# A change to a kernel

A Trainium2 kernel in Tile. Each change is traced through the code before it is run; then its result is given, and at the end why.

## The inputs

From the reference program:

~~~python
D_MODEL = 1024
BATCH = 1
SEQ = 512
DEPTH = 2
N_MIXERS = 4
EPS = 1e-6
D_FF = 2816
REL_BUCKETS = 32
REL_MAX_DIST = 2048
REL_HEADS = 8
A_HEADS = 8
A_HEAD_DIM = D_MODEL // A_HEADS
IDX_HEADS = 8
IDX_DIM = 64
TOPK_MAX = 256
Q_BLOCK = 128
A_SPLITS = (D_MODEL, 2 * D_MODEL, 3 * D_MODEL,
            3 * D_MODEL + IDX_HEADS * IDX_DIM,
            3 * D_MODEL + IDX_HEADS * IDX_DIM + IDX_DIM)
A_IN = 3 * D_MODEL + IDX_HEADS * IDX_DIM + IDX_DIM + IDX_HEADS
B_CHUNK = 128
B_HALF = 3 * D_MODEL
B_GROUPS = 8
C_KERNEL = 31
D_PAIRS = ((128, 1), (512, 4), (2048, 16))
D_NGROUPS = len(D_PAIRS)
D_HEADS = 8
D_HEAD_DIM = 64
D_BLOCK = 128
D_SPAN = D_BLOCK * max(dil for _, dil in D_PAIRS)
D_IN = 3 * D_NGROUPS * D_HEADS * D_HEAD_DIM
D_OUT = D_HEADS * D_HEAD_DIM
kernel_name = "hybrid_interleaved_dsa_gmlp_conv_dilated"
_drawn_inputs = setup_inputs
def setup_inputs(seed: int = 0) -> dict:
    key = jax.random.key(seed)
    ks = jax.random.split(key, 32)
    nrm = lambda k, shape, s: jax.random.normal(k, shape, jnp.float32) * s
    nA, nB, nC, nD = n_uses(0), n_uses(1), n_uses(2), n_uses(3)
    D = D_MODEL
    return {
        "x": nrm(ks[0], (BATCH, SEQ, D), 1.0),
        "norm_g": 1.0 + nrm(ks[1], (DEPTH, 3, D), 0.05),
        "final_g": 1.0 + nrm(ks[2], (D,), 0.05),
        "ffn_w_in": nrm(ks[3], (DEPTH, 2, D, 2 * D_FF), D ** -0.5),
        "ffn_w_out": nrm(ks[4], (DEPTH, 2, D_FF, D), D_FF ** -0.5),
        "rel_table": nrm(ks[5], (REL_BUCKETS, REL_HEADS), 0.5),
        "a_w_in": nrm(ks[6], (nA, D, A_IN), D ** -0.5),
        "a_w_out": nrm(ks[7], (nA, D, D), D ** -0.5),
        "b_w_in": nrm(ks[8], (nB, D, 2 * B_HALF), D ** -0.5),
        "b_b_in": nrm(ks[9], (nB, 2 * B_HALF), 0.02),
        "b_ln_g": 1.0 + nrm(ks[10], (nB, B_HALF), 0.05),
        "b_ln_b": nrm(ks[11], (nB, B_HALF), 0.02),
        "b_w_sp": nrm(ks[12], (nB, B_GROUPS, B_CHUNK, B_CHUNK), B_CHUNK ** -0.5),
        "b_b_sp": 1.0 + nrm(ks[13], (nB, B_GROUPS, B_CHUNK), 0.05),
        "b_w_out": nrm(ks[14], (nB, B_HALF, D), B_HALF ** -0.5),
        "c_w_pw1": nrm(ks[15], (nC, D, 2 * D), D ** -0.5),
        "c_b_pw1": nrm(ks[16], (nC, 2 * D), 0.02),
        "c_w_dw": nrm(ks[17], (nC, C_KERNEL, D), C_KERNEL ** -0.5),
        "c_b_dw": nrm(ks[18], (nC, D), 0.02),
        "c_ln_g": 1.0 + nrm(ks[19], (nC, D), 0.05),
        "c_ln_b": nrm(ks[20], (nC, D), 0.02),
        "c_w_pw2": nrm(ks[21], (nC, D, D), D ** -0.5),
        "c_b_pw2": nrm(ks[22], (nC, D), 0.02),
        "d_w_in": nrm(ks[23], (nD, D, D_IN), D ** -0.5),
        "d_w_out": nrm(ks[24], (nD, D_OUT, D), D_OUT ** -0.5),
    }
def setup_inputs(seed=0):
    import zlib
    import numpy as np
    out = dict(_drawn_inputs(seed))
    spreads = {}
    factors = {'b_b_in': 3.843, 'b_ln_g': 3.371, 'b_ln_b': 8.0, 'b_b_sp': 3.186}
    for name, (base, spread) in spreads.items():
        noise = np.random.default_rng([zlib.crc32(name.encode()), seed]).standard_normal(out[name].shape)
        drawn = base * np.exp(spread * noise) if base else spread * noise
        out[name] = __import__('jax').numpy.asarray(drawn.astype(out[name].dtype))
    for name, factor in factors.items():
        out[name] = (out[name] * factor).astype(out[name].dtype)
    return out
~~~

## The kernel

This version passes the check below. Parts that the changes do not touch are left out, as marked.

~~~python
import itertools
import math
from contextlib import ExitStack
import numpy as np
import concourse.bass as bass
import concourse.tile as tile
from concourse import mybir
from concourse.masks import make_identity
from concourse._compat import with_exitstack
F32 = mybir.dt.float32
F32R = mybir.dt.float32r
I32 = mybir.dt.int32
AF = mybir.ActivationFunctionType
ALU = mybir.AluOpType
PSUM = bass.MemoryType.PSUM
P = 128
D = 1024
S = 512
KD = D // P
NT = S // P
DFF = 2816
EPS = 1e-6
HEADS = 8
IDX_HEADS = 8
IDX_DIM = 64
TOPK = 128
BUCKETS = 32
MAX_DIST = 2048
BH = 3072
NBH = BH // P
GROUPS = 8
GT = NBH // GROUPS
MAGIC = float(0x5F3759DF)
# ... lines 34 to 94 stand in the diff
@with_exitstack
def tile_trunk(ctx: ExitStack, tc, specs_out, xT, wst, gT, rel, onehot, bu, bv, lng, lnb, wspT, bsp, out):
    nc = tc.nc
    const = ctx.enter_context(tc.tile_pool(name="const", bufs=1))
    wpool = ctx.enter_context(tc.tile_pool(name="wpool", bufs=1))
    small = ctx.enter_context(tc.tile_pool(name="small", bufs=1))
    psum = ctx.enter_context(tc.tile_pool(name="psum", bufs=1, space=PSUM))
    dram = ctx.enter_context(tc.tile_pool(name="dram", bufs=1, space=bass.MemoryType.DRAM))
    ctx.enter_context(tc.manual_schedule())
    counter = [0]
    def uname(s):
        counter[0] += 1
        return f"{s}_{counter[0]}"
    def pad(pool, size):
        pool.tile([P, size // 4], F32, name=uname("pad"))
    W = WeightStream(nc, wpool, wst)
    mm = nc.tensor.matmul
    def bank(tag="acc"):
        return psum.tile([P, 512], F32, tag=tag, bufs=4, name=uname(tag))
    H = [const.tile([P, S], F32, name=f"h{j}") for j in range(KD)]
    pad(const, 480)
    XH = [const.tile([P, S], F32R, name=f"xh{j}") for j in range(KD)]
    XL = [const.tile([P, S], F32R, name=f"xl{j}") for j in range(KD)]
    pad(const, 32)
# ... lines 119 to 125 stand in the diff
        nc.sync.dma_start(H[j], xT[j])
    ident = const.tile([P, P], F32, name="ident")
    make_identity(nc, ident)
    ones = const.tile([P, P], F32, name="ones")
    nc.vector.memset(ones, 1.0)
    ones_r = const.tile([P, P], F32R, name="ones_r")
    nc.scalar.activation(ones_r, ones, AF.Copy)
    def rsqrt(v, shape):
        i = small.tile(shape, I32, tag=f"s0_{shape[1]}", bufs=1, name=uname("nwi"))
        t = small.tile(shape, F32, tag=f"s1_{shape[1]}", bufs=1, name=uname("nwt"))
        y = small.tile(shape, F32, tag=f"nwy{shape[1]}", bufs=1, name=uname("nwy"))
        nc.vector.tensor_scalar(i, v.bitcast(I32), 1, None, op0=ALU.logical_shift_right)
        nc.vector.tensor_scalar(y.bitcast(I32), i, -1.0, MAGIC, op0=ALU.mult, op1=ALU.add)
        for _ in range(3):
            nc.vector.tensor_tensor(t, y, y, op=ALU.mult)
            nc.vector.scalar_tensor_tensor(t, t, -0.5, v, op0=ALU.mult, op1=ALU.mult)
            nc.vector.scalar_tensor_tensor(y, t, 1.5, y, op0=ALU.add, op1=ALU.mult)
        return y
    acc = [None]
    def weigh(j, norm):
        g = g_sb[:, norm, j:j + 1]
        nc.scalar.activation(XH[j], H[j], AF.Copy, scale=g)
        nc.vector.scalar_tensor_tensor(XL[j], H[j], g, XH[j].bitcast(F32), op0=ALU.mult, op1=ALU.subtract)
    def square(j, s=slice(0, S), adder=nc.vector):
        if j == 0:
            if s.start == 0:
                acc[0] = small.tile([P, S], F32, tag="acc", bufs=1, name=uname("sqacc"))
            nc.scalar.activation(acc[0][:, s], H[j][:, s], AF.Square)
        else:
            sq = small.tile([P, S], F32, tag="s0_512", bufs=1, name=uname("sq"))
            nc.scalar.activation(sq[:, s], H[j][:, s], AF.Square)
            adder.tensor_tensor(acc[0][:, s], acc[0][:, s], sq[:, s], op=ALU.add)
    def prepare(j, norm):
        weigh(j, norm)
        square(j)
    def token_scale(tag="aux"):
        ah = small.tile([P, S], F32R, tag="s0_512", bufs=1, name=uname("ah"))
        al = small.tile([P, S], F32R, tag="s1_512", bufs=1, name=uname("al"))
        nc.scalar.activation(ah, acc[0], AF.Copy)
        nc.vector.tensor_tensor(al, acc[0], ah.bitcast(F32), op=ALU.subtract)
        ps = bank(tag)
        mm(ps, ones_r, ah, start=True, stop=False)
        mm(ps, ones_r, al, start=False, stop=True)
        v = small.tile([P, S], F32, tag="ms", bufs=1, name=uname("ms"))
        nc.vector.tensor_scalar(v, ps, 1.0 / D, EPS, op0=ALU.mult, op1=ALU.add)
        return rsqrt(v, [P, S])
    def as_columns(rb):
        ps = bank("aux")
        for t in range(NT):
            nc.tensor.transpose(ps[:, t * P:(t + 1) * P], rb[:, t * P:(t + 1) * P], ident)
# ... lines 176 to 186 stand in the diff
        for k in range(K):
            for ps, c in zip(banks, cols):
                mul3(ps, W.take(spec(k, c)), parts(k), k == 0, stop and k == K - 1)
            if k in hooks:
                hooks[k]()
        if K in hooks:
            hooks[K]()
    def single(ps, c, K, spec, parts=x_parts):
        for k in range(K):
            mul3(ps, W.take(spec(k, c)), parts(k), k == 0, k == K - 1)
# ... lines 197 to 276 stand in the diff
        split(rel_sb, rh, rl)
        for s in (slice(0, TBW // 2), slice(TBW // 2, TBW)):
            ps = bank("aux")
            mm(ps[:HEADS, :TBW // 2], rh, oh[:, s], start=True, stop=False)
            mm(ps[:HEADS, :TBW // 2], rl, oh[:, s], start=False, stop=True)
            nc.vector.tensor_copy(rows[:, s], ps[:HEADS, :TBW // 2])
        d = dram.tile([HEADS, P, TBW], F32, name="dist")
        nc.gpsimd.dma_start(d, rows.unsqueeze(1).broadcast_to([HEADS, P, TBW]))
        return d
    def mixer_a(dist, next_norm):
        QI0 = 3 * D
        KI0 = QI0 + IDX_HEADS * IDX_DIM
        WI0 = KI0 + IDX_DIM
        def spec_a(k, c):
            if c == "kw":
                return ("a_w_in", (0,), k * P, [(0, KI0, IDX_DIM), (IDX_DIM, WI0, IDX_HEADS)])
            return ("a_w_in", (0,), k * P, [(0, c, P)])
        with ExitStack() as stack:
            ap = stack.enter_context(tc.tile_pool(name="mixa", bufs=1))
            V = [ap.tile([P, D], F32, name=f"v{t}") for t in range(NT)]
            score = {b: ap.tile([P, (b + 1) * P], F32, name=f"score{b}") for b in range(1, NT)}
            pad(ap, 352)
            rq = ap.tile([P, NT], F32, name="rq")
            caus = ap.tile([P, P], F32, name="caus")
            nc.gpsimd.memset(caus, 0.0)
            nc.gpsimd.affine_select(out=caus, in_=caus, compare_op=ALU.is_ge, fill=MASKED, base=0,
                                    pattern=[[-1, P]], channel_multiplier=1)
            mask = {0: caus}
            R = {}
            def scale():
                R["b"] = token_scale("acc")
            kw = bank()
            pq = [bank("aux") for _ in range(4)]
            group([kw] + pq, ["kw"] + [QI0 + P * i for i in range(4)], KD, spec_a, hooks={1: scale})
            rb = R["b"]
            QK = {}
            def projections(heads, tag):
                for h in heads:
                    for which in range(2):
                        ps = bank(tag)
                        for k in range(KD):
                            mul3(ps, W.take(spec_a(k, which * D + h * P)), x_parts(k), k == 0, k == KD - 1)
                            yield
                        t = ap.tile([P, S], F32, tag="qk", bufs=12, name=uname("qk"))
                        if which:
                            nc.vector.tensor_tensor(t, ps, rb, op=ALU.mult)
                        else:
                            nc.scalar.activation(t, ps, AF.Copy)
                        QK[h, which] = t
            def max8(b, m):
                m[0] = ap.tile([P, 8], F32, tag="m8", bufs=4, name=uname("m8"))
# ... lines 328 to 330 left out
            def to_mask(b):
                nc.vector.tensor_scalar(score[b], score[b], (TAKEN + NOT_CAUSAL) / 2, MASKED,
                                        op0=ALU.is_gt, op1=ALU.mult)
# ... lines 334 to 341 left out
            with tc.tile_pool(name="mixai", bufs=1) as ip:
# ... lines 343 to 347 left out
                lo, hi = slice(0, IDX_DIM), slice(IDX_DIM, P)
# ... lines 349 to 362 left out
                for i, _ in enumerate(projections(range(1), "acc")):
                    if i != KD:
                        continue
                    rc = R["c"] = as_columns(rb)
# ... lines 367 to 395 left out
                def v_half(c, tag):
                    banks = [bank(tag) for _ in range(NT)]
                    for k in range(KD):
                        wh, wl = W.take(*[spec_a(k, 2 * D + c * 512 + i * P) for i in range(4)])
                        for t in range(NT):
                            xh, xl = XH[k][:, t * P:(t + 1) * P], XL[k][:, t * P:(t + 1) * P]
# ... lines 402 to 406 left out
                    for t in range(NT):
                        nc.scalar.activation(V[t][:, c * 512:(c + 1) * 512], banks[t], AF.Copy,
                                             scale=R["c"][:, t:t + 1])
# ... lines 410 to 414 left out
            vp = stack.enter_context(tc.tile_pool(name="mixav", bufs=1))
            pad(vp, 352)
            O = {}
            first = []
# ... lines 419 to 458 left out
            def turn(h, b):
                n = (b + 1) * P
                pr, _ = prob.pop((h, b))
# ... lines 462 to 468 left out
            def values(h, b):
# ... lines 470 to 475 left out
                if b == NT - 1:
                    oh = vp.tile([P, S], F32R, name=f"oh{h}")
# ... lines 478 to 502 left out
            def finish(j, ps):
                nc.vector.tensor_tensor(H[j], ps, H[j], op=ALU.add)
                prepare(j, next_norm)
# ... lines 506 to 509 left out
            last = HEADS - 1
# ... lines 511 to 518 left out
    def mixer_b(next_norm):
        with tc.tile_pool(name="mixb", bufs=1) as bp:
            V = [bp.tile([P, BH], F32, name=f"bv{t}") for t in range(NT)]
            wT = bp.tile([P, GROUPS, P], F32, name="wT")
            wsum = bp.tile([P, GROUPS, P], F32, name="wsum")
# ... lines 524 to 531 left out
            R = {}
            with tc.tile_pool(name="mixbv", bufs=1) as vp:
# ... lines 534 to 543 left out
                for c in range(6):
                    tag = "aux" if c % 2 else "acc"
                    banks = [bank(tag) for _ in range(NT)]
                    for k in range(KD):
                        wh, wl = W.take(*[("b_w_in", (0,), k * P, [(0, BH + c * 512 + i * P, P)]) for i in range(4)])
                        for t in range(NT):
                            xh, xl = XH[k][:, t * P:(t + 1) * P], XL[k][:, t * P:(t + 1) * P]
# ... lines 551 to 571 left out
            rb = R["b"]
# ... lines 573 to 582 left out
            CH = 8
            with tc.tile_pool(name="mixbu", bufs=1) as up:
                Y = {}
                def u_part(d):
                    ps = bank("acc")
                    single(ps, d, KD, lambda k, c: ("b_w_in", (0,), k * P, [(0, c * P, P)]))
                    u = up.tile([P, S], F32, tag="u", bufs=3, name=uname("u"))
                    nc.vector.tensor_tensor(u, ps, rb, op=ALU.mult)
                    nc.scalar.activation(u, u, AF.Gelu_apprx_tanh, bias=bu_sb[:, d:d + 1])
                    return u
                def gated(d, u):
                    g = d // GT
                    W.background_until(lambda: normed[0] >= NT * (d // 4 + 1))
                    ps = bank("aux")
                    for t in range(NT):
                        mm(ps[:, t * P:(t + 1) * P], V[t][:, d * P:(d + 1) * P], wT[:, g, :], start=True, stop=True)
                    t1 = up.tile([P, P], F32, tag="t1", bufs=2, name=uname("t1"))
                    nc.vector.scalar_tensor_tensor(t1, wsum[:, g, :], lnb_sb[:, d:d + 1], bs[:, g, :],
                                                   op0=ALU.mult, op1=ALU.add)
                    y = up.tile([P, NT, P], F32, tag="y", bufs=1, name=uname("y"))
                    nc.vector.scalar_tensor_tensor(y, ps.rearrange("p (t q) -> p t q", q=P), lng_sb[:, d:d + 1],
                                                   t1.unsqueeze(1).broadcast_to([P, NT, P]),
                                                   op0=ALU.mult, op1=ALU.add)
                    yf = y.rearrange("p t q -> p (t q)")
                    nc.vector.tensor_tensor(yf, yf, u, op=ALU.mult)
                    yh = up.tile([P, S], F32R, tag="byh", bufs=CH + 1, name=uname("byh"))
                    yl = up.tile([P, S], F32R, tag="byl", bufs=CH + 1, name=uname("byl"))
                    split(yf, yh, yl)
                    Y[d] = (yh, yl)
                def out_part(ch):
                    d0 = ch * CH
                    last = d0 + CH == NBH
                    def spec(k, c):
                        return ("b_w_out", (0,), (d0 + k) * P, [(0, c * P, P)])
                    banks = {j: bank("acc") for j in range(4)} if last else {}
                    if last:
                        group(banks.values(), range(4), CH, spec, lambda k: Y[d0 + k])
                    for j in range(KD):
                        if j not in banks:
                            banks[j] = bank("aux" if last else "acc")
                            single(banks[j], j, CH, spec, lambda k: Y[d0 + k])
                        nc.vector.tensor_tensor(H[j], banks[j], H[j], op=ALU.add)
                        if last:
                            prepare(j, next_norm)
                u, lag = {}, 2
                for d in range(NBH + lag):
                    if d < NBH:
                        u[d] = u_part(d)
                    if d >= lag:
                        gated(d - lag, u.pop(d - lag))
                    if d > lag and (d - lag) % CH == 0:
                        out_part((d - lag) // CH - 1)
                out_part(NBH // CH - 1)
    def into(norm):
        return lambda j, s: prepare(j, norm)
    def behind(k):
        if k + 1 < KD:
            weigh(k + 1, 0)
# ... lines 641 to 701 stand in the diff
    m = np.arange(TBW)
    d = np.maximum(S - 1 - m, 0)
    half = BUCKETS // 2
    df = np.maximum(d, 1).astype(np.float32)
    large = half + (np.log(df / np.float32(half)) / np.float32(math.log(MAX_DIST / half))
                    * np.float32(BUCKETS - half)).astype(np.int32)
    b = np.where(d < half, d, np.minimum(large, BUCKETS - 1))
    return (np.arange(BUCKETS)[:, None] == b[None, :]).astype(np.float32)
def kernel(**inputs):
    import concourse.bacc as bacc
    from concourse.bass_utils import run_bass_kernel_spmd
    a = {k: np.asarray(v) for k, v in inputs.items()}
    c = np.ascontiguousarray
    gains = np.concatenate([a["norm_g"].reshape(6, D), a["final_g"].reshape(1, D)], axis=0)
    arrays = {
        "xT": c(a["x"][0].T.reshape(KD, P, S)),
        "wst": np.zeros((N_LOADS, P, LOAD * P), np.float32),
        "gT": c(gains.reshape(7, KD, P).transpose(2, 0, 1)),
        "rel": c(a["rel_table"]),
        "onehot": _buckets(),
        "bu": c(a["b_b_in"][0, :BH].reshape(NBH, P).T),
        "bv": c(a["b_b_in"][0, BH:]),
        "lng": c(a["b_ln_g"][0].reshape(NBH, P).T),
# ... lines 725 to 729 left out
    aps = [nc.dram_tensor(f"in_{n}", v.shape, mybir.dt.from_np(v.dtype), kind="ExternalInput").ap()
           for n, v in arrays.items()]
    out = nc.dram_tensor("out_0", (KD, P, S), F32, kind="ExternalOutput").ap()
    specs = []
    with tile.TileContext(nc) as tc:
        tile_trunk(tc, specs, *aps, out)
    wst = arrays["wst"].reshape(N_LOADS, P, LOAD, P)
    for i, (name, lead, r0, cols) in enumerate(specs):
        w = a[name][lead]
        for to, frm, n in cols:
            wst[i // LOAD, :, i % LOAD, to:to + n] = w[r0:r0 + P, frm:frm + n]
    r = run_bass_kernel_spmd(nc, [{f"in_{n}": v for n, v in arrays.items()}], core_ids=[0])
    got = r.results[0]["out_0"]
    return c(got.reshape(D, S).T).reshape(1, S, D)
~~~

## The check

Each version is built for the chip and then run in the instruction-level simulator with its race detector on. The run must end, and the outputs must be finite and agree with the reference within bounds. A version can fail by a data race, a semaphore race, a deadlock, NaN or inf, wrong values, a read of memory that it has not written, or a refusal by the build. The simulator fills memory that was never written with NaN and refuses most reads of bytes that still belong to an earlier tile. Tile gives a tile its slot at its first write; tiles of one tag take their slots in the order in which the code first writes them, while other ready work may be reordered; a deadlock over slots is found when the kernel is built.

## Change 1, to the kernel above

~~~diff
--- before.py
+++ after.py
@@ -34,61 +34,150 @@
 NOT_CAUSAL = -3.0e38
 TAKEN = -3.3e38
 MASKED = -3.0e38
-CONV = 4
 LOAD = 8
-N_PIECES = 4 * 528 + 296 + 576 + 88
-N_LOADS = N_PIECES // LOAD
+HALF = S // 2
+CHUNKS = (3, 4, 3)
+FFN_PLAN = "PPPP" + "SSS" + "P" * 8 + "SSSS" + "P" * 8 + "SSS" + "P" * 6
+PLAN = FFN_PLAN + "P" * 37 + FFN_PLAN + FFN_PLAN + "P" * 72 + FFN_PLAN + "P" * 6
+N_LOADS = sum(4 if k == "S" else 1 for k in PLAN)
+N_PIECES = N_LOADS * LOAD
 TBW = 640
 class WeightStream:
-    AHEAD = 5
-    LOADS_AHEAD = 3
+    RINGS = {"raw": 4, "r22": 1, "w": 3, "x": 2}
+    FORMS = 7
     def __init__(self, nc, pool, dram):
         self.nc, self.pool, self.dram = nc, pool, dram
+        self.spool = None
         self.specs = []
+        self.loads, self.units = [], []
+        for kind in PLAN:
+            base, n = len(self.units), len(self.loads)
+            if kind == "P":
+                self.loads.append(("raw", base))
+                self.units.append(("P", n, 0))
+            else:
+                self.loads += [("raw", base + 4), ("raw", base + 4), ("r22", base + 6), ("raw", base + 5)]
+                self.units += [("F", n, f) for f in range(self.FORMS)]
+        self.used = {r: [] for r in self.RINGS}
         self.raw, self.conv = {}, {}
+        self.sum = None
         self.loaded = self.converted = 0
+        self.current, self.at = -1, LOAD
+        self.half_done = False
         self.background = []
         self.pops = 1
         self.lo_engine = nc.vector
-    def load_first(self, between):
-        self._load_to(1, between)
+    def _free(self, ring, below):
+        used, n = self.used[ring], self.RINGS[ring]
+        return len(used) < n or used[-n] < below
     def _load_to(self, n, between=None):
         while self.loaded < min(n, N_LOADS):
             i = self.loaded
-            t = self.pool.tile([P, LOAD * P], F32, tag="raw", bufs=self.LOADS_AHEAD + 1, name=f"raw{i}")
+            ring, last = self.loads[i]
+            if not self._free(ring, self.converted) or (ring == "r22" and self.spool is None):
+                return
+            if ring == "r22":
+                t = self.spool.tile([P, LOAD * P], F32, tag="r22", bufs=1, name=f"raw{i}")
+            else:
+                t = self.pool.tile([P, LOAD * P], F32, tag="raw", bufs=4, name=f"raw{i}")
+            self.used[ring].append(last)
             if between is None:
                 self.nc.sync.dma_start(t, self.dram[i])
             else:
-                half = CONV * P
+                half = LOAD // 2 * P
                 self.nc.sync.dma_start(t[:, :half], self.dram[i, :, :half])
                 between()
                 self.nc.sync.dma_start(t[:, half:], self.dram[i, :, half:])
             self.raw[i] = t
             self.loaded += 1
+    def _parts(self, u, ring):
+        pool = self.pool if ring == "w" else self.spool
+        hi = pool.tile([P, LOAD * P], F32R, tag=ring + "hi", bufs=self.RINGS[ring], name=f"whi{u}")
+        lo = pool.tile([P, LOAD * P], F32R, tag=ring + "lo", bufs=self.RINGS[ring], name=f"wlo{u}")
+        self.used[ring].append(u)
+        self.conv[u] = (hi, lo)
+        return hi, lo
+    def _split(self, src, hi, lo, s=slice(0, LOAD * P)):
+        self.nc.scalar.activation(hi[:, s], src[:, s], AF.Copy)
+        self.lo_engine.tensor_tensor(lo[:, s], src[:, s], hi[:, s].bitcast(F32), op=ALU.subtract)
+    def start(self, between):
+        self._load_to(1, between)
+    def first_half(self):
+        hi, lo = self._parts(0, "w")
+        self._split(self.raw[0], hi, lo, slice(0, LOAD // 2 * P))
+        self.converted = 1
+    def _source(self, i, f):
+        r11, r21, r22, r12 = (self.raw.get(i + j) for j in range(4))
+        tt = self.nc.vector.tensor_tensor
+        if f == 0:
+            return r11
+        if f == 1:
+            self.sum = self.spool.tile([P, LOAD * P], F32, tag="wsum", bufs=1, name=f"wsum{i}")
+            tt(self.sum, r21, r22, op=ALU.add)
+            return self.sum
+        if f == 2:
+            tt(self.sum, self.sum, r11, op=ALU.subtract)
+            return self.sum
+        if f == 3:
+            return r12
+        if f == 4:
+            tt(r21, r11, r21, op=ALU.subtract)
+            return r21
+        if f == 5:
+            tt(r12, r12, self.sum, op=ALU.subtract)
+            return r12
+        return r22
     def _convert_to(self, n):
-        while self.converted < min(n, N_PIECES // CONV):
-            c = self.converted
-            i, part = divmod(c * CONV, LOAD)
-            self._load_to(i + self.LOADS_AHEAD + (part > 0))
-            src = self.raw[i][:, part * P:(part + CONV) * P]
-            hi = self.pool.tile([P, CONV * P], F32R, tag="whi", bufs=self.AHEAD + 1, name=f"whi{c}")
-            lo = self.pool.tile([P, CONV * P], F32R, tag="wlo", bufs=self.AHEAD + 1, name=f"wlo{c}")
-            self.nc.scalar.activation(hi, src, AF.Copy)
-            self.lo_engine.tensor_tensor(lo, src, hi.bitcast(F32), op=ALU.subtract)
-            self.conv[c] = (hi, lo)
-            self.conv.pop(c - self.AHEAD - 1, None)
+        while self.converted < min(n, len(self.units)):
+            u = self.converted
+            kind, i, f = self.units[u]
+            if kind == "F" and self.spool is None:
+                break
+            self._load_to(self.loaded + 4)
+            rings = [r for r in ("w", "x")[:1 if kind == "P" else 2] if self._free(r, self.current)]
+            if not rings:
+                break
+            src = self.raw[i] if kind == "P" else self._source(i, f)
+            hi, lo = self._parts(u, rings[0])
+            if kind == "P" and u < 3:
+                for h in range(2):
+                    self._split(src, hi, lo, slice(h * LOAD // 2 * P, (h + 1) * LOAD // 2 * P))
+            else:
+                self._split(src, hi, lo)
+            self.conv.pop(u - 8, None)
+            self.raw.pop(i - 8, None)
             self.converted += 1
-            for _ in range(min(self.pops, len(self.background))):
-                self.background.pop(0)()
+            self._load_to(self.loaded + 4)
+            if kind == "P":
+                for _ in range(min(2 * self.pops, len(self.background))):
+                    self.background.pop(0)()
+    def _next(self):
+        self.current += 1
+        u = self.current
+        if u:
+            self._convert_to(u + 1 + min(4, u + 1))
+        assert self.converted > u
+        return u
     def take(self, *specs):
-        at = len(self.specs)
-        c, off = divmod(at, CONV)
-        assert off + len(specs) <= CONV
-        self._convert_to(c + min(self.AHEAD, c + 1))
+        if self.at == LOAD:
+            u, self.at = self._next(), 0
+            assert self.units[u][0] == "P"
+        if self.current == 0 and self.at == LOAD // 2:
+            self._split(self.raw[0], *self.conv[0], slice(LOAD // 2 * P, LOAD * P))
+            self._convert_to(2)
+        s = slice(self.at * P, (self.at + len(specs)) * P)
+        self.at += len(specs)
+        assert self.at <= LOAD
         self.specs += specs
-        hi, lo = self.conv[c]
-        s = slice(off * P, (off + len(specs)) * P)
+        hi, lo = self.conv[self.current]
         return hi[:, s], lo[:, s]
+    def form(self, f, specs):
+        assert self.at == LOAD
+        u = self._next()
+        assert self.units[u][0] == "F" and self.units[u][2] == f
+        if f == 0:
+            self.specs += specs
+        return self.conv[u]
     def background_until(self, done):
         while not done():
             self.background.pop(0)()
@@ -119,7 +208,7 @@
     pad(small, 32)
     g_sb = const.tile([P, 7, KD], F32, name="g_sb")
     nc.gpsimd.dma_start(g_sb, gT)
-    W.load_first(lambda: nc.sync.dma_start(H[0], xT[0]))
+    W.start(lambda: nc.sync.dma_start(H[0], xT[0]))
     for j in range(1, KD):
         if j in (2, 4, 6):
             W._load_to(j // 2 + 1)
@@ -176,11 +265,11 @@
         c = small.tile([P, NT], F32, tag="rcol", bufs=1, name=uname("rcol"))
         nc.vector.tensor_copy(c, ps.rearrange("p (t q) -> p t q", q=P)[:, :, 0])
         return c
-    def mul3(ps, w, x, first, last):
+    def mul3(ps, w, x, first, last, **kw):
         (wh, wl), (xh, xl) = w, x
-        mm(ps, wh, xh, start=first, stop=False)
-        mm(ps, wh, xl, start=False, stop=False)
-        mm(ps, wl, xh, start=False, stop=last)
+        mm(ps, wh, xh, start=first, stop=False, **kw)
+        mm(ps, wh, xl, start=False, stop=False, **kw)
+        mm(ps, wl, xh, start=False, stop=last, **kw)
     def x_parts(k):
         return XH[k], XL[k]
     def group(banks, cols, K, spec, parts=x_parts, hooks={}, stop=True):
@@ -197,80 +286,193 @@
     def split(src, hi, lo):
         nc.scalar.activation(hi, src, AF.Copy)
         nc.vector.tensor_tensor(lo, src, hi.bitcast(F32), op=ALU.subtract)
-    def ffn(layer, which, finish, hooks=None, parts=1):
+    def scale_columns(ps):
+        for t in range(NT):
+            mm(ps[:, t:t + 1], acc[0][:, t * P:(t + 1) * P], ones[:, :1], start=True, stop=True)
+        v = small.tile([P, NT], F32, tag="vcol", bufs=1, name=uname("vcol"))
+        nc.vector.tensor_scalar(v, ps[:, :NT], 1.0 / D, EPS, op0=ALU.mult, op1=ALU.add)
+        return rsqrt(v, [P, NT])
+    def scale_rows(rc, ps):
+        for t in range(NT):
+            mm(ps[:, t * P:(t + 1) * P], rc[:, t:t + 1].broadcast_to([P, P]), ident, start=True, stop=True)
+        rb = small.tile([P, S], F32, tag="nwy512", bufs=1, name=uname("rb"))
+        rh = small.tile([P, S], F32, tag="ms", bufs=1, name=uname("rh"))
+        nc.scalar.activation(rb, ps, AF.Copy)
+        nc.scalar.activation(rh, ps, AF.Copy, scale=0.5)
+        return rb, rh
+    def ffn(layer, which, norm, finish, begin=None, hooks=None, parts=1):
         NJ = DFF // P
-        half = NJ // 2
+        KP = KD // 2
+        n1, n2 = slice(0, HALF), slice(HALF, S)
         with tc.tile_pool(name=uname("ffn"), bufs=1) as fp:
+            W.spool = fp
+            TH = [fp.tile([P, 4, HALF], F32R, name=uname("th")) for _ in range(KP)]
+            TL = [fp.tile([P, 4, HALF], F32R, name=uname("tl")) for _ in range(KP)]
+            def gate_tile():
+                return fp.tile([P, 2, S], F32, tag="gate", bufs=2, name=uname("gate"))
+            def y_tiles():
+                return (fp.tile([P, 2, S], F32R, tag="yh", bufs=4, name=uname("yh")),
+                        fp.tile([P, 2, S], F32R, tag="yl", bufs=4, name=uname("yl")))
+            if begin:
+                begin(y_tiles())
+            def sums(kp):
+                xg, t = gate_tile(), gate_tile()
+                for i in range(2):
+                    k = 2 * kp + i
+                    nc.scalar.activation(xg[:, i], H[k], AF.Copy, scale=g_sb[:, norm, k:k + 1])
+                tt = nc.gpsimd.tensor_tensor
+                tt(t[:, 0, n1], xg[:, 0, n2], xg[:, 0, n1], op=ALU.subtract)
+                tt(t[:, 0, n2], xg[:, 1, n2], xg[:, 0, n2], op=ALU.subtract)
+                tt(t[:, 1, n1], xg[:, 1, n2], t[:, 0, n1], op=ALU.subtract)
+                tt(t[:, 1, n2], xg[:, 1, n1], t[:, 1, n1], op=ALU.subtract)
+                split(t.rearrange("p a b -> p (a b)"), TH[kp].rearrange("p a b -> p (a b)"),
+                      TL[kp].rearrange("p a b -> p (a b)"))
+            def right(f, kp):
+                if f in (0, 3, 5):
+                    k, s = ((2 * kp, n1), (2 * kp + 1, n1), (2 * kp + 1, n2))[(0, 3, 5).index(f)]
+                    return XH[k][:, s], XL[k][:, s]
+                i = {1: 0, 4: 1, 2: 2, 6: 3}[f]
+                return TH[kp][:, i], TL[kp][:, i]
             def spec_in(k, c):
                 return ("ffn_w_in", (layer, which), k * P, [(0, c * P, P)])
-            def activate(psg, psu, rb):
-                gs = fp.tile([P, S], F32, tag="gs", bufs=2, name=uname("gs"))
-                us = fp.tile([P, S], F32, tag="us", bufs=2, name=uname("us"))
-                sg = fp.tile([P, S], F32, tag="sg", bufs=2, name=uname("sg"))
-                a = fp.tile([P, S], F32, tag="a", bufs=2, name=uname("a"))
-                nc.vector.tensor_tensor(gs, psg, rb, op=ALU.mult)
-                nc.scalar.activation(sg, gs, AF.Silu)
-                nc.vector.tensor_tensor(us, psu, rb, op=ALU.mult)
-                nc.vector.tensor_tensor(a, sg, us, op=ALU.mult)
-                yh = fp.tile([P, S], F32R, tag="yh", bufs=half + 1, name=uname("yh"))
-                yl = fp.tile([P, S], F32R, tag="yl", bufs=half + 1, name=uname("yl"))
-                split(a, yh, yl)
-                return yh, yl
-            rb = [None]
+            def spec_pairs(pair):
+                return [spec_in(2 * kp + odd, col + pair + p)
+                        for odd, col in ((0, 0), (0, NJ), (1, NJ), (1, 0)) for p in range(2) for kp in range(KP)]
+            R, Y, later = {}, [], []
+            def as_y(g):
+                yh, yl = y_tiles()
+                flat = "p a b -> p (a b)"
+                nc.scalar.activation(yh.rearrange(flat), g.rearrange(flat), AF.Copy)
+                later.append(lambda: nc.vector.tensor_tensor(yl.rearrange(flat), g.rearrange(flat),
+                                                             yh.rearrange(flat).bitcast(F32), op=ALU.subtract))
+                Y.append((yh, yl))
+            def step():
+                for _ in range(min(1, len(later))):
+                    later.pop(0)()
+            def flush():
+                while later:
+                    later.pop(0)()
+            def plain_pairs(banks, g):
+                for i in range(2):
+                    nc.vector.tensor_tensor(g[:, i], banks[2 * i], R["b"], op=ALU.mult)
+                nc.scalar.activation(g, g, AF.Silu)
+                def up():
+                    for i in range(2):
+                        nc.vector.tensor_tensor(g[:, i], g[:, i], banks[2 * i + 1], op=ALU.mult)
+                later.append(up)
+                later.append(lambda: as_y(g))
+            def two_pairs(pair, tag, between=()):
+                A, B, C = bank(tag), bank(tag), bank(tag)
+                g = gate_tile()
+                specs = spec_pairs(pair)
+                copies = {}
+                def product(f, ps, first, last):
+                    wh, wl = W.form(f, specs)
+                    for p in range(2):
+                        for kp in range(KP):
+                            s = slice((p * KP + kp) * P, (p * KP + kp + 1) * P)
+                            mul3(ps[:, p * HALF:(p + 1) * HALF], (wh[:, s], wl[:, s]), right(f, kp),
+                                 first and kp == 0 and p == 0, last and kp == KP - 1, skip_group_check=True)
+                def copy(name, ps):
+                    copies[name] = fp.tile([P, S], F32, tag=name, bufs=1, name=uname(name))
+                    nc.scalar.activation(copies[name], ps, AF.Copy)
+                def halves(x):
+                    return x.rearrange("p (q n) -> p q n", n=HALF)
+                between = list(between)
+                def tick():
+                    if between:
+                        between.pop(0)()
+                    step()
+                product(0, A, True, True)
+                copy("m1", A)
+                tick()
+                product(1, C, True, True)
+                copy("m5", C)
+                tick()
+                product(2, A, False, True)
+                copy("u2", A)
+                tick()
+                product(3, B, True, True)
+                nc.vector.tensor_tensor(g[:, :, n1], halves(B), halves(copies["m1"]), op=ALU.add)
+                tick()
+                product(4, A, False, True)
+                copy("u3", A)
+                nc.gpsimd.tensor_tensor(copies["u3"], copies["u3"], copies["m5"], op=ALU.add)
+                tick()
+                product(5, C, False, True)
+                nc.vector.tensor_tensor(g[:, :, n2], halves(C), halves(copies["u2"]), op=ALU.add)
+                nc.gpsimd.tensor_tensor(g, g, R["b"].unsqueeze(1).broadcast_to([P, 2, S]), op=ALU.mult)
+                tick()
+                product(6, A, False, True)
+                flush()
+                def up():
+                    nc.vector.tensor_tensor(g[:, :, n1], g[:, :, n1], halves(A), op=ALU.mult)
+                    nc.vector.tensor_tensor(g[:, :, n2], g[:, :, n2], halves(copies["u3"]), op=ALU.mult)
+                later.append(lambda: nc.scalar.activation(g, g, AF.Silu))
+                later.append(up)
+                later.append(lambda: as_y(g))
             def scale():
-                rb[0] = token_scale()
-            for hf in range(2):
-                Y = []
-                p0 = hf * half
-                if hf == 0:
-                    banks = [bank() for _ in range(4)]
-                    group(banks, [0, NJ, 1, NJ + 1], KD, spec_in,
-                          hooks=hooks or {3: scale})
-                    pend = [banks[:2], banks[2:]]
-                else:
-                    pend = []
-                def activate_one():
-                    if pend and rb[0] is not None:
-                        Y.append(activate(*pend.pop(0), rb[0]))
-                for p in range(p0 + len(pend), p0 + half):
-                    tag = "aux" if (p // 2) % 2 else "acc"
-                    psg, psu = bank(tag), bank(tag)
-                    single(psg, p, KD, spec_in)
-                    if rb[0] is None:
-                        W.lo_engine = nc.gpsimd
-                        scale()
-                    elif p == 6:
-                        W.lo_engine = nc.vector
-                    if p > 2:
-                        activate_one()
-                    single(psu, NJ + p, KD, spec_in)
-                    if p > 2:
-                        activate_one()
-                    pend.append((psg, psu))
-                while pend:
-                    activate_one()
+                R["ps"] = R.get("ps") or bank("aux")
+                R["c"] = scale_columns(R["ps"])
+            def spread():
+                R["b"], R["h"] = scale_rows(R["c"], R["ps"])
+            banks = [bank() for _ in range(4)]
+            group(banks, [0, NJ, 1, NJ + 1], KD, spec_in,
+                  hooks={k: lambda k=k: (hooks[k]() if hooks else None, k == 3 and not hooks and scale(),
+                                         k == 5 and not hooks and spread(), k % 2 and sums(k // 2))
+                         for k in range(KD)})
+            g0 = gate_tile()
+            if hooks:
+                R["ps"] = bank("aux")
+            done, n_dp = 0, 0
+            for ci, dps in enumerate(CHUNKS):
+                p0, Y[:] = done, []
+                done += 2 * dps
+                if ci == 0:
+                    done += 2
+                for i in range(dps):
+                    pair = 2 + 2 * n_dp
+                    between = ()
+                    if n_dp == 0:
+                        between = [scale, spread, lambda: plain_pairs(banks, g0)]
+                        between = between if hooks else between[2:]
+                    two_pairs(pair, "acc" if n_dp % 2 else "aux", between)
+                    n_dp += 1
+                flush()
+                n_k = done - p0
+                tag0 = "acc" if n_dp % 2 else "aux"
+                tag1 = "aux" if n_dp % 2 else "acc"
                 def spec_out(k, c, p0=p0):
                     return ("ffn_w_out", (layer, which), (p0 + k) * P, [(0, c * P, P)])
-                n = S // (parts if hf else 1)
+                end = ci == len(CHUNKS) - 1
+                if end:
+                    W.spool = None
+                n = S // (parts if end else 1)
                 for at in range(0, S, n):
                     s = slice(at, at + n)
-                    for j in range(KD):
-                        ps = bank("aux" if (j // 2) % 2 else "acc")
-                        single(ps[:, s], j, half, spec_out, lambda k: (Y[k][0][:, s], Y[k][1][:, s]))
-                        nc.vector.scalar_tensor_tensor(H[j][:, s], ps[:, s], 0.5, H[j][:, s], op0=ALU.mult,
-                                                       op1=ALU.add)
-                        if hf:
+                    def y_parts(k):
+                        return Y[k // 2][0][:, k % 2, s], Y[k // 2][1][:, k % 2, s]
+                    def add(j, ps):
+                        t = gate_tile()[:, 0]
+                        nc.vector.tensor_tensor(t[:, s], ps[:, s], R["h"][:, s], op=ALU.mult)
+                        nc.vector.tensor_tensor(H[j][:, s], H[j][:, s], t[:, s], op=ALU.add)
+                        if end:
                             finish(j, s)
-    def load_table():
-        pad(bp, 416)
+                    first = [bank(tag0) for _ in range(4)]
+                    group([ps[:, s] for ps in first], range(4), n_k, spec_out, y_parts)
+                    for j in range(4):
+                        add(j, first[j])
+                    for j in range(4, KD):
+                        ps = bank(tag1)
+                        single(ps[:, s], j, n_k, spec_out, y_parts)
+                        add(j, ps)
+    def load_table(oh_sb):
         rel_sb = bp.tile([BUCKETS, HEADS], F32, name="rel_sb")
-        oh_sb = bp.tile([BUCKETS, TBW], F32, name="oh_sb")
         nc.gpsimd.dma_start(rel_sb, rel)
         nc.gpsimd.dma_start(oh_sb, onehot)
         return rel_sb, oh_sb
-    def bias_rows(rel_sb, oh_sb):
+    def bias_rows(rel_sb, oh_sb, oh):
         rows = bp.tile([HEADS, TBW], F32, name="rows")
-        oh = bp.tile([BUCKETS, TBW], F32R, name="oh")
         rh = bp.tile([BUCKETS, HEADS], F32R, name="rh")
         rl = bp.tile([BUCKETS, HEADS], F32R, name="rl")
         nc.scalar.activation(oh, oh_sb, AF.Copy)
@@ -641,61 +843,63 @@
         square(k, adder=nc.gpsimd)
         if k == 3:
             dist.append(bias_rows(*table))
-    W._convert_to(1)
+    W.first_half()
     weigh(0, 0)
     with tc.tile_pool(name="bias", bufs=1) as bp:
-        table, dist = load_table(), []
-        ffn(0, 0, into(1), {k: lambda k=k: behind(k) for k in range(KD)})
+        table, dist = [], []
+        def begin(spare):
+            oh, oh_sb = (t.rearrange("p a b -> p (a b)")[:BUCKETS, :TBW] for t in spare)
+            table.extend(load_table(oh_sb.bitcast(F32)))
+            table.append(oh)
+        ffn(0, 0, 0, into(1), begin, {k: lambda k=k: behind(k) for k in range(KD)})
     mixer_a(dist[0], 2)
-    ffn(0, 1, into(3))
-    ffn(1, 0, into(4))
+    ffn(0, 1, 2, into(3))
+    ffn(1, 0, 3, into(4))
     mixer_b(5)
-    with tc.tile_pool(name="outp", bufs=1) as op:
-        pad(op, 480)
-        HG = op.tile([P, KD, S], F32, name="hg")
-        sq = op.tile([P, S], F32, name="last_sq")
-        parts = 2
-        nt = NT // parts
-        def finish(j, s):
-            if j < KD - 1:
-                square(j, s)
-            else:
-                nc.scalar.activation(sq[:, s], H[j][:, s], AF.Square)
-            nc.scalar.activation(HG[:, j, s], H[j][:, s], AF.Copy, scale=g_sb[:, 6, j:j + 1])
-            if s.start and j < 2:
-                (norm_scale if j == 0 else norm_rest)(slice(0, s.start), False)
-        R = {}
-        def norm_scale(s, end):
-            sums = [bank("aux") for _ in range(nt)]
-            for part in (acc[0], sq):
-                for t in range(nt):
-                    at = s.start + t * P
-                    mm(sums[t][:, :1], part[:, at:at + P], ones[:, :1], start=part is not sq, stop=part is sq)
-            v = op.tile([P, nt], F32, tag="v", bufs=1, name=uname("v"))
-            for t in range(nt):
-                nc.vector.tensor_scalar(v[:, t:t + 1], sums[t][:, :1], 1.0 / D, EPS, op0=ALU.mult, op1=ALU.add)
-            R["c"] = rsqrt(v, [P, nt])
-        def norm_rest(s, end):
-            rc = R["c"]
-            ps = bank("aux")
+    parts = 2
+    nt = NT // parts
+    sq = []
+    def finish(j, s):
+        if j < KD - 1:
+            square(j, s)
+        else:
+            if not sq:
+                sq.append(small.tile([P, S], F32, tag="s1_512", bufs=1, name="last_sq"))
+            nc.scalar.activation(sq[0][:, s], H[j][:, s], AF.Square)
+        nc.scalar.activation(H[j][:, s], H[j][:, s], AF.Copy, scale=g_sb[:, 6, j:j + 1])
+        if s.start and j in (4, 5):
+            (norm_scale if j == 4 else norm_rest)(slice(0, s.start), False)
+    R = {}
+    def norm_scale(s, end):
+        sums = [bank("aux") for _ in range(nt)]
+        for part in (acc[0], sq[0]):
             for t in range(nt):
                 at = s.start + t * P
-                mm(ps[:, at:at + P], rc[:, t:t + 1].broadcast_to([P, P]), ident, start=True, stop=True)
-            rb = op.tile([P, S], F32, tag="last_rb", bufs=1, name=uname("last_rb"))
-            nc.scalar.activation(rb[:, s], ps[:, s], AF.Copy)
-            for j in range(KD):
-                o = HG[:, j, s]
-                if end and j not in (0, 3, 6):
-                    nc.vector.tensor_tensor(o, o, ps[:, s], op=ALU.mult)
-                else:
-                    nc.gpsimd.tensor_tensor(o, o, rb[:, s], op=ALU.mult)
-                if j % 2:
-                    queue = nc.gpsimd if not end else nc.sync if j % 4 == 1 else nc.scalar
-                    queue.dma_start(out[j - 1:j + 1, :, s].rearrange("j p s -> p j s"), HG[:, j - 1:j + 1, s])
-        ffn(1, 1, finish, parts=parts)
-        tail = slice(S - S // parts, S)
-        norm_scale(tail, True)
-        norm_rest(tail, True)
+                mm(sums[t][:, :1], part[:, at:at + P], ones[:, :1], start=part is not sq[0], stop=part is sq[0])
+        v = small.tile([P, nt], F32, tag="v", bufs=1, name=uname("v"))
+        for t in range(nt):
+            nc.vector.tensor_scalar(v[:, t:t + 1], sums[t][:, :1], 1.0 / D, EPS, op0=ALU.mult, op1=ALU.add)
+        R["c"] = rsqrt(v, [P, nt])
+    def norm_rest(s, end):
+        rc = R["c"]
+        ps = bank("aux")
+        for t in range(nt):
+            at = s.start + t * P
+            mm(ps[:, at:at + P], rc[:, t:t + 1].broadcast_to([P, P]), ident, start=True, stop=True)
+        rb = small.tile([P, S], F32, tag="nwy512", bufs=1, name=uname("last_rb"))
+        nc.scalar.activation(rb[:, s], ps[:, s], AF.Copy)
+        for j in range(KD):
+            o = H[j][:, s]
+            if end and j not in (0, 3, 6):
+                nc.vector.tensor_tensor(o, o, ps[:, s], op=ALU.mult)
+            else:
+                nc.gpsimd.tensor_tensor(o, o, rb[:, s], op=ALU.mult)
+            queue = nc.gpsimd if not end else nc.sync if j % 2 else nc.scalar
+            queue.dma_start(out[j, :, s], o)
+    ffn(1, 1, 5, finish, parts=parts)
+    tail = slice(S - S // parts, S)
+    norm_scale(tail, True)
+    norm_rest(tail, True)
     assert len(W.specs) == N_PIECES
     specs_out += W.specs
 def _buckets():
~~~

### Trace

1. Hunks in order.
 - Constants: `PLAN`, `N_LOADS`, `N_PIECES`, `HALF`, `CHUNKS`.
 - `WeightStream`: tags raw (4), r22 (1), whi/wlo (3), xhi/xlo (2), wsum (1), plus `form`.
 - Start: `W.start`.
 - `mul3`: gains `**kw`.
 - `scale_columns`/`scale_rows`: tags vcol, nwy512, ms.
 - `ffn`: seven-product block multiply, tags gate, yh, yl, m1, m5, u2, u3, PSUM acc/aux.
 - `load_table`/`bias_rows`: one-hot in a spare y pair.
 - Tail: HG removed, H scaled in place and stored.

2. Counts. FFN_PLAN has 4+8+8+6=26 P loads and 10 S units of 4 loads, so 66 loads or 528 pieces. The code takes 4·8=32 pieces, ten `spec_pairs` of 4·2·4=32, then 64, 64 and 48: 528. Pairs are 2+20=22=NJ. Mixer A 37·8=296 matches the old constant; mixer B 192+192+192=576=72·8. The extra "P"*6 is the last chunk's 6·8 pieces read twice under `parts=2`. `assert len(W.specs) == N_PIECES` holds, and every `form` starts with `at == LOAD`.

3. Are loads present when `_source` reads them? Load order is r11, r21, r22, r12 with last units b+4, b+4, b+6, b+5. At f=1 `converted` is b+1; the previous r22's last unit is at most b-1, so r22 loads. The raw tile four back belongs to an earlier unit, so r21 and r12 load as well. For f=4 r11 and r21 are still held (last b+4), and f=5 holds r12. No `None` reaches `tt`.

4. Can `assert self.converted > u` fail? When `current` becomes u with u unconverted, all entries of `used["w"]` are below u, so `_free("w", u)` is true. Steady P state: `used[-3] < u` lets units u, u+1, u+2 exist. The slot of u-1 is reused at once, tighter than before. Each printed caller emits its matmuls before the next take (`mul3(ps, W.take(...))`, `product`, `v_half` within an iteration), so no reader follows the reuse. Lines 506 to 518 are partly left out.

5. First trips. `start` loads raw0, and j=2,4,6 load 1..3. `first_half` writes pieces 0..3. The fifth take has `at == 4`, so `self._split(self.raw[0], *self.conv[0], ...)` fills the rest before it is returned. Only then is load 4 issued (`used[-4]`=0 < 1). Closed.

6. Does a unit of the next ffn land in a dying `spool`? Ten P units separate the last S of one ffn from the first S of the next even with no mixer, beyond four raw slots and three w slots. After `W.spool = None`, r22 loads return and F conversions break. The next ffn sets `W.spool = fp` before its fourth P. Closed.

7. Algebra. Left blocks: A11 gate/even, A21 up/even, A22 up/odd, A12 gate/odd, as in `spec_pairs`. `sum` is S1=A21+A22, then S2=S1-A11; r21 becomes S3=A11-A21; r12 becomes S4=A12-S2. Right: slot 0 T1=B12-B11, slot 1 T3=B22-B12, slot 2 T2=B22-T1, slot 3 B21-T2. Products: A=A11·B11 (m1); C=S1·T1 (m5); A+=S2·T2 (u2); B=A12·B21, so C11=B+m1; A+=S3·T3, so C22=u3+m5; C+=S4·B22, so C12=C+u2; A+=A22·(B21-T2)=C21. Each matches what `up` multiplies. In-place updates of sum and r12 follow the split that needed the old value, that of r21 the add into sum that read it.

8. Accumulation in one bank. `start` is true only at p=0, kp=0. The Trainium skill's PSUM page says the first flagged matmul clears the bits of the whole bank, and later ones overwrite where clear. So p=1, on disjoint columns 256..511, overwrites first and then adds. Products 2, 4, 5 and 6 have start false on set bits and add. Copies between are reads of a partial sum, which that page allows when synchronised; Tile orders them.

9. Scaling. Only the gate gets `R["b"]` before Silu; up stays unscaled and `R["h"]`=0.5·r multiplies the output per token, which is equal by linearity. `scale_rows` yields rc[n] in every row. `rh` in "ms" and `rb` in "nwy512" must survive the ffn: `prepare` uses only acc and s0_512, and the tail's `last_rb` takes nwy512 after the last `g*R["b"]`. Closed.

10. Gate ring of 2. In the first block g0 is first written in tick 1 or 3, g after product 3. g0's subtraction runs by tick 5. The next g' is written after its product 3 with only g live; `flush` empties before g''. `add` takes gates after `flush`. Y order: g0's `as_y` precedes g's, so Y[0] holds rows 0 and 1. Chunks need 4, 4, 3 y pairs in 4 slots; the spare pair ends at `bias_rows` (k=3) before any Y. u3 is read by `up` at tick 2, before its rewrite after product 4.

11. PSUM. First block: acc holds four plain banks, aux A, B, C plus `R["ps"]`, four. Deferred `up` reads A of one tag while the next block uses the other. At the end n_dp=10: tag0 is aux, tag1 acc; `finish(4)` takes two aux banks after the four were added, one more at j=5. No circular wait.

12. Operands. GpSimd computes only on SBUF (xg, t, g, u3, m5, rb, H among others). Vector instructions have at most one PSUM input. oh_sb is a yl tile bitcast to F32 for an F32 DMA, so no cast; 640 ≤ 1024 columns, and `oh` is written by the activation as F32R before its matmuls.

13. Tail. Squares precede the in-place gain on H[j][:, s]. Part 2 touches columns 256..511 while `norm_scale(slice(0,256))` reads the acc and sq written in part 1. sq sits in s1_512, otherwise idle; sq[0] exists since j=7 of part 1. Each store reads H after its multiply, and every output half is stored once.

14. Space in the first ffn, bytes per partition.
 - const: 49152+480+32+224+1536=51424.
 - wpool: 16384+24576=40960.
 - small: 32+10240 plus nine 32-byte tags, 10560.
 - ffn: 32768 (TH, TL)+8192+32768+8192+4096+16384+4096=106496.
 - bias: 2560+96=2656.
 - Total: 212096, against about 212,800, leaving about 700 bytes.

 Left-out mixer lines could add small tags; the printed lines fit.

15. Background. `2*self.pops` per eight pieces equals the old one per four; `background_until` still drains. The consumers are partly left out, so this remains unproved but keeps the rate.

16. Weighing. No fault was met. The riskiest access is the reuse of a w slot right after its unit, closed by `used[-n] < below` with `below` equal to `current`. The residual risks are the margin of about 700 bytes and the hidden mixer lines. The forecast is a pass.

Verdict before the run: it passes the check (chance of passing: 77 in 100).

### Result

The version passed the check.

## Why change 1 passed

A near version deadlocked:

~~~text
DeadlockException: Deadlock detected!
Tile aux_1409_18824 (needed by I-18826, InstMatmult from kernel.py::878) is waiting for a slot of tag 'aux' of pool 'psum' (bufs=4); all of that tag's slots are held by aux_1404_18731, aux_1405_18732, aux_1406_18733, aux_1408_18823.
If the tiles on a line above must be live at the same time, raise bufs= for their tag or give some of them another tag.
  line 938, in kernel: with tile.TileContext(nc) as tc:
~~~

From that version to this one:

~~~diff
--- before.py
+++ after.py
@@ -266,9 +266,9 @@
         nc.vector.tensor_copy(c, ps.rearrange("p (t q) -> p t q", q=P)[:, :, 0])
         return c
-    def mul3(ps, w, x, first, last):
+    def mul3(ps, w, x, first, last, **kw):
         (wh, wl), (xh, xl) = w, x
-        mm(ps, wh, xh, start=first, stop=False)
-        mm(ps, wh, xl, start=False, stop=False)
-        mm(ps, wl, xh, start=False, stop=last)
+        mm(ps, wh, xh, start=first, stop=False, **kw)
+        mm(ps, wh, xl, start=False, stop=False, **kw)
+        mm(ps, wl, xh, start=False, stop=last, **kw)
     def x_parts(k):
         return XH[k], XL[k]
@@ -373,5 +373,5 @@
                             s = slice((p * KP + kp) * P, (p * KP + kp + 1) * P)
                             mul3(ps[:, p * HALF:(p + 1) * HALF], (wh[:, s], wl[:, s]), right(f, kp),
-                                 first and kp == 0, last and kp == KP - 1)
+                                 first and kp == 0 and p == 0, last and kp == KP - 1, skip_group_check=True)
                 def copy(name, ps):
                     copies[name] = fp.tile([P, S], F32, tag=name, bufs=1, name=uname(name))
@@ -868,6 +868,6 @@
             nc.scalar.activation(sq[0][:, s], H[j][:, s], AF.Square)
         nc.scalar.activation(H[j][:, s], H[j][:, s], AF.Copy, scale=g_sb[:, 6, j:j + 1])
-        if s.start and j < 2:
-            (norm_scale if j == 0 else norm_rest)(slice(0, s.start), False)
+        if s.start and j in (4, 5):
+            (norm_scale if j == 4 else norm_rest)(slice(0, s.start), False)
     R = {}
     def norm_scale(s, end):
~~~

The tightest place is the shared `aux` tag in the last ffn. After ten double pairs `n_dp % 2` is 0, so `tag0` is `aux`, and `first = [bank(tag0) for _ in range(4)]` fills all four slots before any `add`. In the second part `finish` also asks for `aux` banks: two `sums` in `norm_scale`, one `ps` in `norm_rest`. The guard `if s.start and j in (4, 5):` delays this until `add(0)` to `add(3)` have read the four banks; j=4 and j=5 accumulate in `acc`, so three requests meet four free slots.

The near version used `if s.start and j < 2:`. After `add(0)` only one slot is free. By the counter, `aux_1404`, `aux_1405` and `aux_1406` are `first[1]` to `first[3]`, number 1407 is the gate tile of `add(0)`, and `aux_1408` and `aux_1409` are the two `sums`. The loops over `t` write `sums[1]` before any read of `sums[0]`, so `aux_1408` stays held, while the adds that free the other three come later in program order. The waiting `InstMatmult` is the one into `sums[1]`: the last hunk of the diff starts at line 868, which puts the message's line 878 at `mm(sums[t][:, :1], ...)`. The other two hunks change only arguments of the matmuls and take no tile, so the guard alone removes the deadlock. The rule, here under `tc.manual_schedule()`: all `bufs=4` slots are held, as the message says, and the reads that would free them come, in their engine's written order, behind an instruction that needs the waiting write (here the `nc.vector.tensor_scalar` that reads `sums[1]`). The build stops there, so nothing reaches a chip.

The trace in hindsight. The forecast was right. Step 11 decided it: "finish(4) takes two aux banks after the four were added, one more at j=5" is the order that the near version broke. It gave this place one sentence and, in step 16, ranked the w-slot reuse as riskier. Recounted and confirmed: 66 loads and 528 pieces per ffn in step 2, and 212096 bytes with about 700 spare in step 14. Steps 4, 14 and 15 leaned on left-out mixer lines; the pass settles for the check the space margin, the slot reuse and the background drain.

To carry over. Under `manual_schedule`, when a callback inside a loop takes PSUM tiles of a tag whose slots a preceding group has filled, count how many of those banks have had their last read at the callback's trip, and compare the rest plus the new tiles that must be live at the same time with `bufs`.
